# A change to a kernel

A Trainium2 kernel in raw Bass for eight cores. Each change is traced through the code before it is run; then its result is given, and at the end why.

## The reference

~~~python
import math
import jax, jax.numpy as jnp
from jax import lax
import numpy as np
D_MODEL = 1024
BATCH = 4
SEQ = 4096
DEPTH = 2
D_MIX = D_MODEL
N_MIXERS = 4
D_GROUP = D_MIX // N_MIXERS
HEADS_PER_MIXER = 4
HEAD_DIM = D_GROUP // HEADS_PER_MIXER
CHUNK = 128
CONF_KERNEL = 31
POOL_WINDOWS = (2, 4, 8, 16)
SHORT_KERNEL = 3
N_EXPERTS = 16
N_EXPERT_GROUPS = 4
EXPERTS_PER_GROUP = N_EXPERTS // N_EXPERT_GROUPS
TOP_K = 2
D_EXPERT = 512
D_IN_GMLP = 2 * D_GROUP
D_IN_CONF = 2 * D_GROUP
D_IN_POOL = D_GROUP
D_IN_SCONV = 3 * D_GROUP
D_IN = D_IN_GMLP + D_IN_CONF + D_IN_POOL + D_IN_SCONV
ALPHA = (2 * DEPTH) ** 0.25
BETA = (8 * DEPTH) ** -0.25
LN_EPS = 1e-5
RMS_EPS = 1e-6
kernel_name = "hybrid_gmlp_conformer_pool_shortconv_sharedrouter_moe"
def layer_norm(x, g, b):
    xf = x.astype(jnp.float32)
    mu = jnp.mean(xf, -1, keepdims=True)
    var = jnp.mean(jnp.square(xf - mu), -1, keepdims=True)
    y = (xf - mu) * lax.rsqrt(var + LN_EPS)
    return (y * g.astype(jnp.float32) + b.astype(jnp.float32)).astype(x.dtype)
def group_rms_norm(y, g):
    B_, S_, _ = y.shape
    yf = y.astype(jnp.float32).reshape(B_, S_, N_MIXERS, D_GROUP)
    yf = yf * lax.rsqrt(jnp.mean(jnp.square(yf), -1, keepdims=True) + RMS_EPS)
    return (yf.reshape(B_, S_, D_MIX) * g.astype(jnp.float32)).astype(y.dtype)
def causal_depthwise_conv(x, w):
    K, C = w.shape
    return lax.conv_general_dilated(
        x, w[:, None, :].astype(x.dtype), window_strides=(1,),
        padding=[(K - 1, 0)], dimension_numbers=('NWC', 'WIO', 'NWC'),
        feature_group_count=C)
def spatial_gating_mixer(z, ln_g, ln_b, w_s, b_s):
    u, v = jnp.split(z, 2, axis=-1)
    v = layer_norm(v, ln_g, ln_b)
    B_, S_, _ = v.shape
    v = v.reshape(B_, S_ // CHUNK, CHUNK, HEADS_PER_MIXER, HEAD_DIM)
    mask = jnp.tril(jnp.ones((CHUNK, CHUNK), dtype=bool))
    w = jnp.where(mask, w_s, 0).astype(v.dtype)
    s = jnp.einsum('hts,bnshd->bnthd', w, v) + b_s.T[:, :, None].astype(v.dtype)
    return u * s.reshape(B_, S_, D_GROUP)
def conformer_conv_mixer(z, dw_w, dw_b, ln_g, ln_b, pw):
    a, g = jnp.split(z, 2, axis=-1)
    h = a * jax.nn.sigmoid(g)
    h = causal_depthwise_conv(h, dw_w) + dw_b.astype(h.dtype)
    h = jax.nn.silu(layer_norm(h, ln_g, ln_b))
    return h @ pw
def multiscale_pool_mixer(z, w_grp, scale):
    B_, S_, _ = z.shape
    G = len(POOL_WINDOWS)
    zg = z.astype(jnp.float32).reshape(B_, S_, G, HEAD_DIM)
    csum = jnp.pad(jnp.cumsum(zg, axis=1), ((0, 0), (1, 0), (0, 0), (0, 0)))
    windows = jnp.array(POOL_WINDOWS, dtype=jnp.int32)
    t = jnp.arange(S_, dtype=jnp.int32)[:, None]
    lo_idx = jnp.maximum(t + 1 - windows, 0)
    window_sum = csum[:, 1:] - csum[:, lo_idx, jnp.arange(G)]
    count = jnp.minimum(t + 1, windows).astype(jnp.float32)
    pooled = (window_sum / count[None, :, :, None] - zg).astype(z.dtype)
    y = jnp.einsum('bsgd,gde->bsge', pooled, w_grp).reshape(B_, S_, D_GROUP)
    return y * scale
def short_gated_conv_mixer(z, conv_w):
    b_gate, c_gate, h = jnp.split(z, 3, axis=-1)
    return b_gate * causal_depthwise_conv(c_gate * h, conv_w)
def hybrid_mixer(x, w_in, gm_ln_g, gm_ln_b, gm_w_s, gm_b_s, cf_dw_w, cf_dw_b,
                 cf_ln_g, cf_ln_b, cf_pw, pool_w, pool_scale, sc_w, mix_norm_g, w_o):
    z = x @ w_in
    o1 = D_IN_GMLP
    o2 = o1 + D_IN_CONF
    o3 = o2 + D_IN_POOL
    z_a, z_b, z_c, z_d = z[..., :o1], z[..., o1:o2], z[..., o2:o3], z[..., o3:]
    y = jnp.concatenate([
        spatial_gating_mixer(z_a, gm_ln_g, gm_ln_b, gm_w_s, gm_b_s),
        conformer_conv_mixer(z_b, cf_dw_w, cf_dw_b, cf_ln_g, cf_ln_b, cf_pw),
        multiscale_pool_mixer(z_c, pool_w, pool_scale),
        short_gated_conv_mixer(z_d, sc_w),
    ], axis=-1)
    return group_rms_norm(y, mix_norm_g) @ w_o
def grouped_moe(x, router_w, router_b, w_gate, w_up, w_down):
    B_, S_, D = x.shape
    xt = x.reshape(-1, D)
    logits = (xt @ router_w).astype(jnp.float32)
    sel = logits + router_b.astype(jnp.float32)
    grp = sel.reshape(-1, N_EXPERT_GROUPS, EXPERTS_PER_GROUP)
    grp_score = lax.top_k(grp, TOP_K)[0].sum(-1)
    best = jnp.argmax(grp_score, axis=-1)
    in_group = (jnp.arange(N_EXPERTS) // EXPERTS_PER_GROUP)[None, :] == best[:, None]
    masked = jnp.where(in_group, sel, -jnp.inf)
    _, idx = lax.top_k(masked, TOP_K)
    gates = jax.nn.softmax(jnp.take_along_axis(logits, idx, axis=-1), axis=-1)
    dense_gates = (jax.nn.one_hot(idx, N_EXPERTS, dtype=jnp.float32) * gates[..., None]).sum(1)
    y = jnp.zeros(xt.shape, jnp.float32)
    for e in range(N_EXPERTS):
        h = jax.nn.silu(xt @ w_gate[e]) * (xt @ w_up[e])
        y = y + dense_gates[:, e:e + 1] * (h @ w_down[e]).astype(jnp.float32)
    return y.astype(x.dtype).reshape(B_, S_, D)
def setup_inputs(seed: int = 0) -> dict:
    key = jax.random.key(seed)
    ks = jax.random.split(key, 24)
    L = DEPTH
    def nrm(k, shape, scale):
        return jax.random.normal(k, shape, jnp.float32) * scale
    return {
        "x": nrm(ks[0], (BATCH, SEQ, D_MODEL), 1.0),
        "w_in": nrm(ks[1], (L, D_MODEL, D_IN), D_MODEL ** -0.5),
        "gm_ln_g": 1.0 + nrm(ks[2], (L, D_GROUP), 0.02),
        "gm_ln_b": nrm(ks[3], (L, D_GROUP), 0.02),
        "gm_w_s": nrm(ks[4], (L, HEADS_PER_MIXER, CHUNK, CHUNK), CHUNK ** -0.5),
        "gm_b_s": 1.0 + nrm(ks[5], (L, HEADS_PER_MIXER, CHUNK), 0.02),
        "cf_dw_w": nrm(ks[6], (L, CONF_KERNEL, D_GROUP), CONF_KERNEL ** -0.5),
        "cf_dw_b": nrm(ks[7], (L, D_GROUP), 0.02),
        "cf_ln_g": 1.0 + nrm(ks[8], (L, D_GROUP), 0.02),
        "cf_ln_b": nrm(ks[9], (L, D_GROUP), 0.02),
        "cf_pw": nrm(ks[10], (L, D_GROUP, D_GROUP), D_GROUP ** -0.5),
        "pool_w": nrm(ks[11], (L, len(POOL_WINDOWS), HEAD_DIM, HEAD_DIM), HEAD_DIM ** -0.5),
        "pool_scale": 1.0 + nrm(ks[12], (L, D_GROUP), 0.02),
        "sc_w": nrm(ks[13], (L, SHORT_KERNEL, D_GROUP), SHORT_KERNEL ** -0.5),
        "mix_norm_g": 1.0 + nrm(ks[14], (L, D_MIX), 0.02),
        "w_o": nrm(ks[15], (L, D_MIX, D_MODEL), BETA * D_MIX ** -0.5),
        "ln1_g": 1.0 + nrm(ks[16], (L, D_MODEL), 0.02),
        "ln1_b": nrm(ks[17], (L, D_MODEL), 0.02),
        "router_w": nrm(ks[18], (D_MODEL, N_EXPERTS), D_MODEL ** -0.5),
        "router_b": nrm(ks[19], (N_EXPERTS,), 0.01),
        "exp_w_gate": nrm(ks[20], (L, N_EXPERTS, D_MODEL, D_EXPERT), D_MODEL ** -0.5),
        "exp_w_up": nrm(ks[21], (L, N_EXPERTS, D_MODEL, D_EXPERT), D_MODEL ** -0.5),
        "exp_w_down": nrm(ks[22], (L, N_EXPERTS, D_EXPERT, D_MODEL), BETA * D_EXPERT ** -0.5),
        "ln2_g": 1.0 + nrm(ks[23], (L, D_MODEL), 0.02),
        "ln2_b": nrm(jax.random.fold_in(ks[23], 1), (L, D_MODEL), 0.02),
    }
def reference(x, w_in, gm_ln_g, gm_ln_b, gm_w_s, gm_b_s, cf_dw_w, cf_dw_b, cf_ln_g,
              cf_ln_b, cf_pw, pool_w, pool_scale, sc_w, mix_norm_g, w_o, ln1_g, ln1_b,
              router_w, router_b, exp_w_gate, exp_w_up, exp_w_down, ln2_g, ln2_b):
    for l in range(DEPTH):
        m = hybrid_mixer(x, w_in[l], gm_ln_g[l], gm_ln_b[l], gm_w_s[l], gm_b_s[l],
                         cf_dw_w[l], cf_dw_b[l], cf_ln_g[l], cf_ln_b[l], cf_pw[l],
                         pool_w[l], pool_scale[l], sc_w[l], mix_norm_g[l], w_o[l])
        x = layer_norm(ALPHA * x + m, ln1_g[l], ln1_b[l])
        f = grouped_moe(x, router_w, router_b, exp_w_gate[l], exp_w_up[l], exp_w_down[l])
        x = layer_norm(ALPHA * x + f, ln2_g[l], ln2_b[l])
    return x
~~~

## The kernel

This version passes the check below. Parts that the changes do not touch are left out, as marked.

~~~python
from contextlib import ExitStack
import numpy as np
import concourse.bass as bass
import concourse.mybir as mybir
from concourse.bass_utils import run_bass_kernel_spmd
F32 = mybir.dt.float32
BF16 = mybir.dt.bfloat16
I32 = mybir.dt.int32
U32 = mybir.dt.uint32
ALU = mybir.AluOpType
AF = mybir.ActivationFunctionType
AX = mybir.AxisListType
_DSZ = {F32: 4, BF16: 2, I32: 4, U32: 4}
L = 2
D = 1024
# ... lines 16 to 19 left out
T = TM + HALO
NT = T // 128
NE = 16
DE = 512
NB = 512
ALPHA = float((2 * L) ** 0.25)
LN_EPS = 1e-5
RMS_EPS = 1e-6
BLOCKS = [(0, 128), (128, 512), (640, 512), (1152, 512), (1664, 384), (2048, 128)]
XW = D + 4
# ... lines 30 to 45 left out
def _pair_positions():
    def place(want):
        want = list(want)
# ... lines 49 to 51 left out
        def perms(xs):
            if not xs:
                yield []
            for i in range(len(xs)):
                for rest in perms(xs[:i] + xs[i + 1:]):
                    yield [xs[i]] + rest
        for pos in perms(want):
            if all(even([pos[k] for k, pr in enumerate(PAIRS) if e in pr]) for e in range(4)):
                return pos
# ... lines 61 to 66 stand in the diff
        self.h = handle
        self.dtype = dtype
        self.whole = whole
        self.entries = {}
# ... lines 71 to 86 left out
class Tile:
    def __init__(self, pool):
        self.pool = pool
        self.seq = None
        self.first = None
        self.last = None
        self.slot = None
        self.left = 0
        self.hist = {}
    def __call__(self, f0=0, f1=None, p0=0, p1=None, fn=None, dt=None):
        pl = self.pool
        if f1 is None:
            f1 = pl.F
        if p1 is None:
            p1 = pl.P
        assert 0 <= f0 < f1 <= pl.F and 0 <= p0 < p1 <= pl.P, (pl.name, f0, f1, p0, p1)
        return Ref(self, p0, p1, f0, f1, fn)
class Ref:
    __slots__ = ("tile", "p0", "p1", "f0", "f1", "fn")
    def __init__(self, tile, p0, p1, f0, f1, fn):
# ... lines 107 to 111 left out
        self.fn = fn
    def v(self, fn):
        g = self.fn
        return Ref(self.tile, self.p0, self.p1, self.f0, self.f1, fn if g is None else (lambda ap: fn(g(ap))))
# ... lines 116 to 128 left out
    def ap(self):
        a = self.buf.h[self.p0:self.p1, self.f0:self.f1]
        return a if self.fn is None else self.fn(a)
def _ov(a, b):
    return a[0] < b[1] and b[0] < a[1] and a[2] < b[3] and b[2] < a[3]
def _cov(o, i):
# ... lines 135 to 141 stand in the diff
        self.e = eng
        self.ticket = 0
        self.seen = {}
LAT = 0.14
DMA_BW = 0.34e6
DMA_LAT = 2.0
class Prog:
    def __init__(self, nc, st):
# ... lines 150 to 156 left out
        self.engs = [self.pe, self.act, self.dve, self.pool, self.sp]
        self.ops = []
        self.sems = {}
        for E in self.engs:
# ... lines 161 to 164 left out
        for E, n in ((self.sp, 24), (self.pool, 24)):
            for k in range(n):
                key = "d_%s%d" % (E.name, k)
                self.sems[key] = st.enter_context(nc.semaphore(key))
# ... lines 169 to 173 left out
    def sbpool(self, name, n, F, dt=F32, P=128):
        p = Pool(name, P, F, dt)
        for k in range(n):
            h = self.st.enter_context(self.nc.sbuf_tensor("s_%s%d" % (name, k), [P, F], dt))
            p.slots.append(Buf(h, dt, False))
        p.free = [(0.0, k) for k in range(n)]
        return p
    def sb(self, name, F, dt=F32, P=128):
        return Tile(self.sbpool(name, 1, F, dt, P))
    def dram(self, name, parts):
        p = Pool(name, 1, parts, F32)
# ... lines 185 to 191 stand in the diff
        o.w = list(w)
        o.r = list(r)
        o.dur = dur
        o.idx = len(self.ops)
        o.prio = o.idx + self.prio_shift
# ... lines 197 to 202 stand in the diff
        o.end = 0.0
        self.ops.append(o)
# ... lines 205 to 211 stand in the diff
                    if (wr or x.tile.pool.whole) and _ov(box, b):
                        for q in p:
                            if wr or q.E is not o.E:
                                preds[q.idx] = q
            for x in o.w:
                b = x.box
                for (box, wr), p in x.tile.hist.items():
                    if _ov(box, b):
                        for q in p:
                            preds[q.idx] = q
            preds.pop(o.idx, None)
            o.npred = len(preds)
            for q in preds.values():
                q.succ.append(o)
# ... lines 226 to 231 left out
            for x in o.r:
                h = x.tile.hist
                k = (x.box, False)
                h.setdefault(k, []).append(o)
# ... lines 236 to 238 left out
            o.tiles = list(seen.values())
            for t in o.tiles:
                t.left += 1
                if t.seq is None:
                    t.seq = t.pool.n_tiles
                    t.pool.n_tiles += 1
                    t.first = o.idx
                t.last = o.idx
    def spares(self):
        pools = {}
        for o in self.ops:
            for t in o.tiles:
                pools.setdefault(id(t.pool), (t.pool, {}))[1][id(t)] = t
        for p, ts in pools.values():
            ev = []
            for t in ts.values():
                ev.append((t.first, 1))
                ev.append((t.last + 0.5, -1))
# ... lines 257 to 262 left out
            assert p.spare >= 0, (p.name, most, len(p.slots))
    def schedule(self):
        self.link()
        self.spares()
        ready = {E.name: [] for E in self.engs}
        for o in self.ops:
            if o.npred == 0:
                ready[o.E.name].append(o)
        efree = {E.name: 0.0 for E in self.engs}
        tab = None
        dma_free = 0.0
        order = []
        n = len(self.ops)
        while len(order) < n:
            best = None
            for E in self.engs:
                ef = efree[E.name]
                cand = None
                for o in ready[E.name]:
                    s = o.ready
                    ok = True
                    need = {}
# ... lines 285 to 314 left out
            for t in o.tiles:
                if t.slot is None:
# ... lines 317 to 322 left out
                    else:
                        p.next_seq += 1
                        while p.next_seq in p.given:
                            p.next_seq += 1
                            q = p.live.get(p.next_seq - 1)
                            if q is not None:
# ... lines 329 to 331 left out
            dur = o.dur
            if E is self.act and o.tab is not None:
                if tab is not None and o.tab != tab:
                    dur += 2.6
                tab = o.tab
            if o.kind == "d":
                efree[E.name] = s + dur
                st = max(s + dur, dma_free)
                dma_free = st + o.nbytes / DMA_BW
                end = dma_free + DMA_LAT
            else:
                end = s + dur
                efree[E.name] = end
                if o.kind == "r":
                    for e in o.engs:
                        efree[e.name] = max(efree[e.name], efree[e.name] + 0.15)
            o.end = end
            for t in o.tiles:
                t.left -= 1
                if end > (t.hist.get("end") or 0.0):
                    t.hist["end"] = end
                if t.left == 0:
                    p = t.pool
                    del p.live[t.seq]
                    if t.hist.get("early"):
                        p.early -= 1
                    p.free.append((t.hist["end"] + LAT, t.slot))
                    p.free.sort()
            for q in o.succ:
                lat = 0.0 if (q.E is E and o.kind == "c" and E is self.pe) else (0.06 if q.E is E else LAT)
                if end + lat > q.ready:
                    q.ready = end + lat
                q.npred -= 1
                if q.npred == 0:
                    ready[q.E.name].append(q)
            order.append(o)
        self.length = max(o.end for o in order)
        return order
    def stuck(self, ready):
        out = []
        for E in self.engs:
            for o in sorted(ready[E.name], key=lambda o: o.prio)[:2]:
                out.append((E.name, o.idx, [(t.pool.name, t.seq, t.pool.next_seq, len(t.pool.free)) for t in o.tiles
                                            if t.slot is None]))
        return out
    def region(self, fn, w, r, engs, dur=0.4, E=None):
        o = self.add(E or self.dve, fn, w, r, dur, "r")
        o.engs = engs
        return o
    def _wait(self, E, sk, val):
        if E.seen.get(sk, 0) >= val:
            return
        E.e.wait_ge(self.sems[sk], val)
        E.seen[sk] = val
    def emit(self, order):
        for o in order:
# ... lines 388 to 393 stand in the diff
                    if (wr or (x.buf.whole and (sk != E.name or o.kind == "r"))) and _ov(box, b) and need.get(sk, 0) < val:
                        need[sk] = val
            for x in o.w:
                b = x.box
                for (box, sk, wr), val in x.buf.entries.items():
                    if _ov(box, b):
                        if sk == E.name and E is self.pe and o.kind == "c":
                            continue
                        if need.get(sk, 0) < val:
                            need[sk] = val
            if dma:
# ... lines 405 to 407 left out
                if self.dcount[key]:
                    need[key] = max(need.get(key, 0), self.dcount[key])
            if o.kind == "r":
                def wait(engs=o.engs, need=need):
                    for e in engs:
                        for sk, val in need.items():
                            if e.seen.get(sk, 0) < val:
                                e.e.wait_ge(self.sems[sk], val)
                ins = o.fn(wait)
            else:
                for sk, val in need.items():
                    self._wait(E, sk, val)
                ins = o.fn(E.e)
            if dma:
                self.dcount[key] += 16
                ins.then_inc(self.sems[key], 16)
                sk, val = key, self.dcount[key]
            else:
# ... lines 426 to 431 stand in the diff
                if o.kind != "r":
                    for k in [k for k in ent if _cov(b, k[0])]:
                        del ent[k]
                ent[(b, sk, True)] = val
            for x in o.r:
                x.buf.entries[(x.box, sk, False)] = val
# ... lines 438 to 440 left out
def build(n_layers=L, stop=None):
    nc = bass.Bass("TRN2", target_bir_lowering=False)
    def din(name, shape):
        return nc.dram_tensor(name, list(shape), F32, kind="ExternalInput").ap()
    x_d = din("x", [T, D])
    cst_d = din("cst", [128, 352])
    hm_d = din("hm", [128, 2])
    rbb_d = din("rbb", [128, NE])
    pp_d = din("pp", [L, 128, NPP])
    bc3_d = din("bc3", [L, 128, 768])
    lnp_d = din("lnp", [L, 128, 4096])
    gmwT_d = din("gmwT", [L, 128, 512])
    pbd_d = din("pbd", [L, 256, 128])
    w_in_d = din("w_in", [L, D, 2048])
    w_o_d = din("w_o", [L, D, D])
    cf_pw_d = din("cf_pw", [L, 256, 256])
    rw_d = din("router_w", [D, NE])
    wg_d = din("exp_w_gate", [L, NE, D, DE])
    wu_d = din("exp_w_up", [L, NE, D, DE])
# ... lines 460 to 482 stand in the diff
        for k in range(8):
            h = st.enter_context(nc.psum_tensor("ps%d" % k, [128, 512], F32))
# ... lines 485 to 495 stand in the diff
        identb = pg.sb("identb", 128, BF16)
        uppb = pg.sb("uppb", 128, BF16)
        onesb = pg.sb("onesb", 128, BF16)
# ... lines 499 to 501 left out
        rwb = pg.sb("rwb", 8 * NE, BF16)
        ppb = pg.sbpool("ppb", 2, NPP)
        bc3p = pg.sbpool("bc3", 1, 768)
        pwbp = pg.sbpool("pwb", 1, 512, BF16)
        pbdp = pg.sbpool("pbd", 1, 256, BF16)
        wmp = pg.sbpool("wm", 1, 512, BF16)
        cntp = pg.sbpool("cnt", 2, NQ)
        gcntp = pg.sbpool("gcnt", 2, 4)
        spm = pg.sb("spm", NT)
        ovi = pg.sbpool("ovi", L, 4, I32)
        nspi = pg.sbpool("nspi", L, 1, I32)
        iota17 = pg.sb("iota17", NT)
        mark = st.enter_context(nc.sbuf_tensor("s_mark", [1, 60 * L], BF16))
# ... lines 515 to 544 left out
        def act(out, in_, func, bias=None, scale=None, n=None):
            kw = {}
            if bias is not None:
                kw["bias"] = bias
            if scale is not None:
# ... lines 550 to 553 left out
            pg.add(ACT, lambda e: e.activation(out=out.ap, in_=in_.ap, func=func,
                                               **{k: (a.ap if isinstance(a, Ref) else a) for k, a in kw.items()}),
                   [out], rr, d, tab=TABS.get(func))
        def val(s):
            return s.ap if isinstance(s, Ref) else s
        def dd(E, n, two):
            if E is POOL:
                return 0.15 + n * (0.0022 if two else 0.0013)
            return 0.13 + n * 0.0011
        def tt(E, out, a, b, op, n=None):
            pg.add(E, lambda e: e.tensor_tensor(out=out.ap, in0=a.ap, in1=b.ap, op=op), [out], [a, b],
                   dd(E, n or out.n, True))
        def ts(E, out, a, s1, op0, s2=None, op1=None, n=None):
            rr = [a] + [s for s in (s1, s2) if isinstance(s, Ref)]
            if op1 is None:
                fn = lambda e: e.tensor_scalar(out=out.ap, in0=a.ap, scalar1=val(s1), scalar2=None, op0=op0)
            else:
                fn = lambda e: e.tensor_scalar(out=out.ap, in0=a.ap, scalar1=val(s1), scalar2=val(s2), op0=op0, op1=op1)
            pg.add(E, fn, [out], rr, dd(E, n or out.n, False))
        def stt(out, a, s, b, op0, op1, n=None):
            rr = [a, b] + ([s] if isinstance(s, Ref) else [])
            pg.add(DVE, lambda e: e.scalar_tensor_tensor(out=out.ap, in0=a.ap, scalar=val(s), in1=b.ap, op0=op0, op1=op1),
                   [out], rr, dd(DVE, n or out.n, True) + 0.05)
        def cpy(E, out, in_, n=None):
            n = n or out.n
            if E is ACT:
                pg.add(E, lambda e: e.copy(out=out.ap, in_=in_.ap), [out], [in_], 0.2 + n * 0.00084)
            else:
# ... lines 582 to 589 stand in the diff
            pg.add(DVE, lambda e: e.bn_aggr(out=out.ap, in_=in_.ap), [out], [in_], 0.13)
        def rsum(out, in_, n):
            pg.add(DVE, lambda e: e.reduce_sum(out=out.ap, in_=in_.ap, axis=AX.X), [out], [in_], 0.07 + n * 0.00108)
        def rsq(out, in_, eps, scale=None):
            act(out, in_, AF.Ln, bias=eps, scale=scale)
            act(out, out, AF.Exp, scale=-0.5)
        dma(SP, cst(), cst_d, [cst()], [], 128 * 1408)
        for t, d_ in ((hm, hm_d), (rbb, rbb_d)):
            dma(SP, t(), d_, [t()], [], 8192)
        mset(DVE, ones(), 1.0)
        mset(DVE, onesb(), 1.0)
        mset(DVE, epsl(), LN_EPS)
        mset(DVE, epsr(), RMS_EPS)
# ... lines 603 to 614 stand in the diff
        inuse = [0]
        def newk():
            inuse[0] += 1
            return Tile(KP)
        def drop(n, most=11):
            inuse[0] -= n
            while stream and stream[0] is not None and inuse[0] < most:
                stream.pop(0)()
        def want_w_in(l, lw):
            lw.win = [None] * 4
            def piece(c):
# ... lines 626 to 631 stand in the diff
        def want_w_o(l, lw):
            lw.wo = [None] * 2
            def piece(c):
                t = newk()
                dma(POOL, t().v(lambda ap: ap.rearrange("p (k n) -> p k n", k=4)),
                    w_o_d[l, c * 512:(c + 1) * 512, :].rearrange("(k p) n -> p k n", p=128), [t()], lw.after, 128 * 4096 * 4)
# ... lines 638 to 654 stand in the diff
        def load_params(l, lw):
            lw.pp = Tile(ppb)
            lw.bc3 = Tile(bc3p)
            lw.pwb = Tile(pwbp)
            lw.pbd = Tile(pbdp)
            lw.wm = Tile(wmp)
            dma(SP, lw.pp(), pp_d[l], [lw.pp()], [], 128 * NPP * 4)
            dma(SP, lw.bc3(), bc3_d[l], [lw.bc3()], [], 128 * 768 * 4)
            wst = Tile(FP)
            dma(SP, wst(0, 512), gmwT_d[l], [wst(0, 512)], [], 128 * 2048)
            dma(POOL, lw.pwb().v(lambda ap: ap.rearrange("p (k n) -> p k n", k=2)),
                cf_pw_d[l].rearrange("(k p) n -> p k n", p=128), [lw.pwb()], [], 256 * 1024)
            dma(POOL, lw.pbd().v(lambda ap: ap.rearrange("p (k n) -> p k n", k=2)),
                pbd_d[l].rearrange("(k p) n -> p k n", p=128), [lw.pbd()], [], 256 * 512)
            tt(DVE, lw.wm().v(lambda ap: ap.rearrange("p (h t) -> p h t", h=4)),
               wst(0, 512).v(lambda ap: ap.rearrange("p (h t) -> p h t", h=4)),
               maskT.v(lambda ap: ap.rearrange("p (o t) -> p o t", o=1).to_broadcast([128, 4, 128])), ALU.mult, n=512)
# ... lines 672 to 680 stand in the diff
            for j in range(2):
                for k in range(31):
                    c = PP_DW + j * 31 + k
                    o = lw.dg[j](k * 128, (k + 1) * 128)
                    if k % 2:
                        ts(POOL, o, identb(), lw.pp(c, c + 1), ALU.mult, 0.0, ALU.add)
# ... lines 687 to 689 left out
        for a, c in zip(rsem, rsem[1:]):
            assert c.num == a.num + 1
        rswd = [st.enter_context(nc.semaphore("rw%d" % k)) for k in range(L)]
        osem = [[st.enter_context(nc.semaphore("og%d_%d" % (g, k))) for k in range(5)] for g in range(4 * L)]
        regs = [nc.alloc_registers("og%d" % k) for k in range(5)]
        ENGN = [E.name for E in pg.engs]
        def done(E=DVE):
            marks[0] += 1
            o = mark[0:1, marks[0] - 1:marks[0]]
            if E is ACT:
                return nc.scalar.copy(out=o, in_=onesb(0, 1, 0, 1).ap)
            return E.e.memset(o, 0.0)
        class Chain:
            def __init__(self, sems):
                self.sems = sems
                self.keys = [PE, ACT, DVE, "load", "store"]
# ... lines 706 to 708 left out
            def wait(self, E, k):
                if k >= 0 and self.seen.get((E.name, k), 0) < self.count[k]:
                    E.e.wait_ge(self.sems[k], self.count[k])
                    self.seen[(E.name, k)] = self.count[k]
            def do(self, E, fn, w, r, d=None):
                need = {}
                for lst, wr in ((r, False), (w, True)):
                    for t in lst:
                        for (k, kw), v in self.hist.setdefault(id(t), {}).items():
                            if (wr or kw or t.pool.whole) and not (E is PE and self.keys[k] is PE):
                                need[k] = max(need.get(k, 0), v)
                for k, v in need.items():
                    if self.seen.get((E.name, k), 0) < v:
# ... lines 722 to 725 left out
                ins = fn(E.e)
# ... lines 727 to 731 left out
        class Steps:
# ... lines 733 to 741 left out
            def wait(self, E, k, v):
                if self.seen.get((E.name, k), 0) < v:
                    E.e.wait_ge(self.sem(k), v)
                    self.seen[(E.name, k)] = v
            def do(self, E, fn, w, r, d=False):
                need = {}
# ... lines 748 to 771 left out
            def end(self, engs=None):
                engs = engs or pg.engs
# ... lines 774 to 776 left out
                nc.multi_engine_barrier([E.e.engine for E in engs], sems_to_clear=range(rsem[0].num, rsem[-1].num + 1))
        def spill_region(l, lw):
# ... lines 779 to 811 left out
            def tile_body(i):
                S = Steps()
                S.do(SP, lambda e: e.dma_start(out=x().ap, in_=xs_d[bass.ds(i + SPILL0, 128), :]), [x], [], True)
                gt, t1 = rt(0, 16), rt(16, 40)
# ... lines 816 to 867 left out
            def store_body(t):
# ... lines 869 to 876 left out
                for k, v in S.count.items():
                    S.wait(POOL, k, v)
                scatter_dma(l, x(0, D), rgi(16, 17))(POOL.e).then_inc(rswd[l], 16)
# ... lines 880 to 882 left out
            def expert_body(ex, gt):
                S = Steps()
                V = lambda fn, w_, r_: S.do(DVE, fn, w_, r_)
                def load(t, src_of):
                    for c in range(2):
                        sf_ = stg[c]
                        i_ = sf_().ap.bitcast(F32)
                        src, dst = src_of(c, i_)
# ... lines 891 to 921 left out
        def group_overflow(l, lw, g):
# ... lines 923 to 932 left out
            def load():
                xb, pt = Tile(BP), bank()
                def fn():
# ... lines 936 to 945 left out
            def up(e4, w):
# ... lines 947 to 949 left out
                def fn():
# ... lines 951 to 968 left out
                part(fn, [b0, b1, sg, hT] + ([go] if e4 == 0 else []), [wg(), wu(), to(), cst(), xo()], [PE, ACT, DVE], DVE)
            def down(e4, w):
# ... lines 971 to 973 left out
                def fn():
# ... lines 975 to 983 left out
                part(fn, [b0, b1, xo], [wd(), hT(), go()], [PE, DVE], DVE)
            def store():
                def fn():
# ... lines 987 to 996 left out
                    V(lambda e: e.tensor_tensor(out=go(24, 25).ap, in0=lw.gcn(g, g + 1).ap, in1=iota_p.ap, op=ALU.is_gt), [go], [])
                    V(lambda e: e.scalar_tensor_tensor(out=go(25, 26).ap, in0=xo(D + 2, D + 3).ap, scalar=-60000.0,
                                                       in1=go(24, 25).ap, op0=ALU.add, op1=ALU.mult), [go], [xo, go])
                    V(lambda e: e.tensor_scalar(out=go(25, 26).ap, in0=go(25, 26).ap,
                                                scalar1=60000.0 + (0 if l == L - 1 else HALO), scalar2=None, op0=ALU.add), [go], [go])
                    V(lambda e: e.tensor_copy(out=go(26, 27).ap.bitcast(I32), in_=go(25, 26).ap), [go], [go])
                    C.do(POOL, scatter_dma(l, xo(0, D), go(26, 27).v(lambda ap: ap.bitcast(I32))), [], [xo, go], "store")
                    C.wait(POOL, 4)
                w = [xo, go]
                def body(wait):
                    with nc.If_cmp(regs[g], 0, "IS_GT"):
                        wait()
                        fn()
                    return done(POOL)
                pg.region(body, [xo(), go(), (OUTD if l == L - 1 else SOD)(24 + g, 25 + g)],
                          [cst(), epsl(), lw.ln2(), lw.gcn(), ZD()], [DVE, ACT, POOL], 0.25, POOL)
            return load, up, down, store
        def load_counts(l, lw):
            gi = lw.gi
            engs = pg.engs
            def body(wait):
                wait()
                for g in range(4):
# ... lines 1020 to 1029 stand in the diff
        def make_xT(l, b, xs):
            t0, nb = BLOCKS[b]
            xT = newk()
            for r, x in enumerate(xs):
                xb = Tile(BP)
# ... lines 1035 to 1041 left out
        def win(lw, kc, c0, c1):
            t = lw.win[c0 // 512]
            c = c0 % 512
            return t(kc * 512 + c, kc * 512 + c + (c1 - c0))
        def zmm(lw, bk, xT, nb, col0):
            for kc in range(8):
                mm(bk(0, nb), win(lw, kc, col0, col0 + 128), xT(kc * nb, (kc + 1) * nb), kc == 0, kc == 7)
        def G_tile(lw, xT, nb, r, y):
            c0 = r * 128
            puv = bank()
            for kc in range(8):
                mm(puv(), xT(kc * nb + c0, kc * nb + c0 + 128), lw.win[0](kc * 512, (kc + 1) * 512), kc == 0, kc == 7)
# ... lines 1054 to 1061 left out
            vb = Tile(GB)
# ... lines 1063 to 1077 left out
            yb = Tile(GB)
# ... lines 1079 to 1084 left out
        def rms_group(lw, yf, nb, gcol, y, c0, sqscale=None):
            p = bank()
            for j in range(2):
                sq = Tile(FP)
                act(sq(0, nb), yf[j], AF.Square, scale=sqscale[j] if sqscale else None)
                mm(p(0, nb), ones(), sq(0, nb), j == 0, j == 1, f32=True)
            ve = Tile(FP)
# ... lines 1092 to 1260 left out
        def router(l, b, lg, xs, cnt_in, gc_in):
            nt = len(xs)
# ... lines 1263 to 1265 left out
            i0 = BLOCKS[b][0] // 128
# ... lines 1267 to 1303 left out
            cnt = Tile(cntp)
# ... lines 1305 to 1314 left out
            gb = ohb(n24, n24 + n4)
# ... lines 1316 to 1327 left out
            gcn = Tile(gcntp)
# ... lines 1329 to 1335 left out
            t1 = sc(12, 12 + nt)
# ... lines 1337 to 1381 left out
        def moe_layer(l, lw, more):
# ... lines 1383 to 1397 left out
            def expert(g, e4, tiles, w, between):
# ... lines 1399 to 1404 left out
                for fc in range(4):
# ... lines 1406 to 1418 left out
                    sg = Tile(FP)
# ... lines 1420 to 1449 left out
            lw.ln2 = load_lnp(l, 1)
# ... lines 1451 to 1453 left out
            for g in range(4):
# ... lines 1455 to 1458 left out
                for e4 in range(4):
                    w = lw.ex[g * 4 + e4]
                    assert None not in w
# ... lines 1462 to 1465 left out
                    drop(3)
# ... lines 1467 to 1478 left out
            drop(4)
            spill_region(l, lw)
            stream and stream.pop(0)
            drop(0, 7)
        def mixer_layer(l, lw):
            last = l == L - 1
# ... lines 1485 to 1490 stand in the diff
            mset(DVE, spm(), 0.0)
            for b, (t0, nb) in enumerate(BLOCKS):
                so = last and b == 0
# ... lines 1494 to 1528 stand in the diff
                st_.nb = nb
                if so:
                    continue
# ... lines 1532 to 1542 stand in the diff
            cpy(DVE, lw.gi(), gcn())
            s = Tile(SMP)
            rsum(s(0, 1), spm(), NT)
            p = bank()
# ... lines 1547 to 1551 left out
        dma(POOL, rwb(), rw_d.rearrange("(p k) n -> p (k n)", k=8), [rwb()], [], 128 * 512)
        lws = [W() for _ in range(L)]
        for l, lw in enumerate(lws):
            lw.after = []
            lw.ex = [None] * NE
            want_w_in(l, lw)
            stream.append(None)
            want_w_o(l, lw)
            stream.append(None)
            for e in range(NE):
                want_expert(l, lw, e)
        for l, lw in enumerate(lws):
            nx = lws[l + 1] if l + 1 < L else None
            mixer_layer(l, lw)
            def more(l=l, nx=nx):
                if nx is not None:
                    load_params(l + 1, nx)
            moe_layer(l, lw, more)
            if nx is not None:
                load_diag(nx)
                nx.ln1 = load_lnp(l + 1, 0)
                ts(POOL, nx.ln1(), nx.ln1(), ALPHA, ALU.mult, 0.0, ALU.add, n=2048)
# ... lines 1574 to 1602 left out
def kernel(x, w_in, gm_ln_g, gm_ln_b, gm_w_s, gm_b_s, cf_dw_w, cf_dw_b, cf_ln_g, cf_ln_b, cf_pw, pool_w,
# ... lines 1604 to 1607 left out
    pp = np.zeros((L, 128, NPP), np.float32)
# ... lines 1609 to 1664 left out
~~~

## The check

Each version is built for the chip and then run in the instruction-level simulator with its race detector on. The run must end, and the outputs must be finite and agree with the reference within bounds. A version can fail by a data race, a semaphore race, a deadlock, NaN or inf, wrong values, a read of memory that it has not written, or a refusal by the build. The simulator fills memory that was never written with NaN and refuses most reads of bytes that still belong to an earlier tile.

## Change 1, to the kernel above

~~~diff
--- before.py
+++ after.py
@@ -61,6 +61,7 @@
         return None
     return place((0, 2, 4, 5, 6, 10)), place((3, 7, 8, 9, 11, 13))
 POSA, POSB = _pair_positions()
+PRE = (4, 6, 8, 10, 11, 13, 14, 15)
 NPOS = 14
 class Buf:
     def __init__(self, handle, dtype, whole):
@@ -135,7 +136,7 @@
     return o[0] <= i[0] and i[1] <= o[1] and o[2] <= i[2] and i[3] <= o[3]
 class Op:
     __slots__ = ("E", "fn", "w", "r", "dur", "idx", "npred", "succ", "ready", "kind", "nbytes", "newt", "tiles", "tab",
-                 "end", "prio", "engs")
+                 "end", "prio", "engs", "deps", "sk", "val")
 class Eng:
     def __init__(self, name, eng):
         self.name = name
@@ -185,7 +186,7 @@
         p.slots.append(Buf(None, F32, False))
         p.free = [(0.0, 0)]
         return Tile(p)
-    def add(self, E, fn, w=(), r=(), dur=0.1, kind="c", nbytes=0, tab=None):
+    def add(self, E, fn, w=(), r=(), dur=0.1, kind="c", nbytes=0, tab=None, deps=()):
         o = Op()
         o.E = E
         o.fn = fn
@@ -197,6 +198,7 @@
         o.kind = kind
         o.nbytes = nbytes
         o.tab = tab
+        o.deps = list(deps)
         o.succ = []
         o.npred = 0
         o.ready = 0.0
@@ -205,7 +207,7 @@
         return o
     def link(self):
         for o in self.ops:
-            preds = {}
+            preds = {q.idx: q for q in o.deps}
             for x in o.r:
                 b = x.box
                 for (box, wr), p in x.tile.hist.items():
@@ -388,6 +390,9 @@
             E = o.E
             dma = o.kind == "d"
             need = {}
+            for q in o.deps:
+                if need.get(q.sk, 0) < q.val:
+                    need[q.sk] = q.val
             for x in o.r:
                 b = x.box
                 for (box, sk, wr), val in x.buf.entries.items():
@@ -426,6 +431,7 @@
                 E.ticket += 1
                 ins.then_inc(self.sems[E.name], 1)
                 sk, val = E.name, E.ticket
+            o.sk, o.val = sk, val
             for x in o.w:
                 ent = x.buf.entries
                 b = x.box
@@ -460,23 +466,24 @@
     wd_d = din("exp_w_down", [L, NE, DE, D])
     xs_d = nc.dram_tensor("xs_rows", [NROWS, XW], F32).ap()
     x1_d = nc.dram_tensor("x1_rows", [T, D], F32).ap()
+    bw_d = nc.dram_tensor("bw", [L, NE, 3, 128, 4096], BF16).ap()
     out_d = nc.dram_tensor("out", [TM, D], F32, kind="ExternalOutput").ap()
     with ExitStack() as st:
         pg = Prog(nc, st)
         PE, ACT, DVE, POOL, SP = pg.pe, pg.act, pg.dve, pg.pool, pg.sp
         KP = pg.sbpool("k", 11, 4096, BF16)
         XP = pg.sbpool("x", 9, XW)
-        FP = pg.sbpool("f", 11, 544)
+        FP = pg.sbpool("f", 15, 544)
         HP = pg.sbpool("h", 4, 544, BF16)
-        BP = pg.sbpool("b", 3, 1024, BF16)
+        BP = pg.sbpool("b", 2, 1024, BF16)
         TP = pg.sbpool("t", 1, 1024, BF16)
         XO = pg.sbpool("xo", 1, XW)
         GO = pg.sbpool("go", 1, 32)
         GP = pg.sbpool("g", 5, 256)
-        GB = pg.sbpool("gb", 4, 256, BF16)
+        GB = pg.sbpool("gb", 2, 256, BF16)
         SMP = pg.sbpool("sm", 12, 32)
         LP = pg.sbpool("lp", 1, 2048)
-        RP = pg.sbpool("r", 10, 96)
+        RP = pg.sbpool("r", 6, 96)
         RBP = pg.sbpool("rb", 2, 112, BF16)
         PSP = Pool("ps", 128, 512, F32, True)
         PSP.names = []
@@ -485,11 +492,12 @@
             PSP.slots.append(Buf(h, F32, True))
         PSP.free = [(0.0, k) for k in range(8)]
         IXP = pg.sbpool("ix", 2, 32, U32)
-        YP = pg.sbpool("y", 3, 2048, BF16)
+        YP = pg.sbpool("y", 2, 2048, BF16)
         OUTD = pg.dram("outd", 40)
         XSD = pg.dram("xsd", 32)
         SOD = pg.dram("sod", 40)
         ZD = pg.dram("zd", 32)
+        BWD = [pg.dram("bwd%d" % l, NE * 3) for l in range(L)]
         cst = pg.sb("cst", 352)
         hm = pg.sb("hm", 2)
         rbb = pg.sb("rbb", NE)
@@ -582,8 +590,8 @@
                 pg.add(E, lambda e: e.tensor_copy(out=out.ap, in_=in_.ap), [out], [in_], dd(E, n, False))
         def mset(E, out, v):
             pg.add(E, lambda e: e.memset(out.ap, v), [out], [], 0.1 + out.n * 0.001)
-        def dma(E, out, in_, w, r, nbytes):
-            pg.add(E, lambda e: e.dma_start(out=val(out), in_=val(in_)), w, r, 1.0 if E is POOL else 0.08, "d", nbytes)
+        def dma(E, out, in_, w, r, nbytes, deps=()):
+            pg.add(E, lambda e: e.dma_start(out=val(out), in_=val(in_)), w, r, 1.0 if E is POOL else 0.08, "d", nbytes, deps=deps)
         def bns(out, in_, n=None):
             pg.add(DVE, lambda e: e.bn_stats(out=out.ap, in_=in_.ap), [out], [in_], 0.1 + (n or in_.n) * 0.00115)
         def bna(out, in_):
@@ -603,12 +611,12 @@
         cpy(DVE, identb(), identf)
         tt(DVE, uppb(), maskT, identf, ALU.subtract)
         cpy(DVE, iota17(), cst(300, 300 + NT))
-        def zero_rows(after):
-            zt = Tile(XP)
-            mset(POOL, zt(), 0.0)
+        def zero_rows(deps):
+            zt = Tile(XO)
+            mset(DVE, zt(), 0.0)
             dma(SP, x1_d[0:HALO, :], zt(0, D), [ZD(31, 32)], [zt(0, D)], 128 * D * 4)
             for q in range(NQ + 5):
-                dma(SP, xs_d[q * 128:(q + 1) * 128, :], zt(), [ZD(q, q + 1)], [zt()] + after, 128 * XW * 4)
+                dma(SP, xs_d[q * 128:(q + 1) * 128, :], zt(), [ZD(q, q + 1)], [zt()], 128 * XW * 4, deps=deps)
         class W:
             pass
         stream = []
@@ -626,6 +634,7 @@
                 t = newk()
                 dma(POOL, t().v(lambda ap: ap.rearrange("p (k n) -> p k n", k=8)),
                     w_in_d[l, :, c * 512:(c + 1) * 512].rearrange("(p k) n -> p k n", k=8), [t()], [], 128 * 4096 * 4)
+                t.load = pg.ops[-1]
                 lw.win[c] = t
             for c in range(4):
                 stream.append(lambda c=c: piece(c))
@@ -638,17 +647,35 @@
                 lw.wo[c] = t
             for c in range(2):
                 stream.append(lambda c=c: piece(c))
+        def expert_src(l, e, k):
+            if k < 2:
+                return (lambda ap: ap.rearrange("p (c n) -> p c n", c=2),
+                        (wg_d, wu_d)[k][l, e].rearrange("(p c k) n -> p c (k n)", c=2, k=4))
+            return (lambda ap: ap.rearrange("p (k n) -> p k n", k=4),
+                    wd_d[l, e].rearrange("(k p) n -> p k n", p=128))
+        def copy_ahead(l, e, k):
+            deps = pg.ops[-1:]
+            if l == 0:
+                deps = deps + zeroed[-1:]
+            v, src = expert_src(l, e, k)
+            dma(POOL, v(bw_d[l, e, k]), src, [BWD[l](e * 3 + k, e * 3 + k + 1)], [], 128 * 4096 * 6, deps=deps)
+        zeroed = []
+        ahead = []
+        ticks = [0]
+        def tick(l):
+            ticks[0] += 1
+            if ahead and ticks[0] % 2 == 0:
+                copy_ahead(l, *ahead.pop(0))
         def want_expert(l, lw, e):
             lw.ex[e] = [None] * 3
             def piece(k):
                 t = newk()
-                if k < 2:
-                    o = t().v(lambda ap: ap.rearrange("p (c n) -> p c n", c=2))
-                    src = (wg_d, wu_d)[k][l, e].rearrange("(p c k) n -> p c (k n)", c=2, k=4)
+                if e in PRE:
+                    b_ = BWD[l](e * 3 + k, e * 3 + k + 1)
+                    dma(SP, t(), bw_d[l, e, k], [t()], [b_], 128 * 4096 * 2)
                 else:
-                    o = t().v(lambda ap: ap.rearrange("p (k n) -> p k n", k=4))
-                    src = wd_d[l, e].rearrange("(k p) n -> p k n", p=128)
-                dma(POOL, o, src, [t()], lw.after, 128 * 4096 * 4)
+                    v, src = expert_src(l, e, k)
+                    dma(POOL, t().v(v), src, [t()], lw.after, 128 * 4096 * 4)
                 lw.ex[e][k] = t
             for k in range(3):
                 stream.append(lambda k=k: piece(k))
@@ -672,9 +699,9 @@
             for j in range(2):
                 tt(DVE, lw.pp(PP_PG + j, PP_PG + j + 1), lw.pp(PP_PSC + j, PP_PSC + j + 1),
                    lw.pp(PP_MG + 2 + j, PP_MG + 3 + j), ALU.mult)
-        def load_lnp(l, which):
+        def load_lnp(l, which, after=()):
             t = Tile(LP)
-            dma(SP, t(), lnp_d[l, :, which * 2048:(which + 1) * 2048], [t()], [], 128 * 8192)
+            dma(SP, t(), lnp_d[l, :, which * 2048:(which + 1) * 2048], [t()], list(after), 128 * 8192)
             return t
         def load_diag(lw):
             lw.dg = [newk(), newk()]
@@ -1020,10 +1047,10 @@
                     nc.regs_load(regs[g], gi(g, g + 1, 0, 1).ap)
                 return done()
             pg.region(body, [], [gi()], engs)
-        def load_x(l, i):
+        def load_x(l, i, deps):
             x = Tile(XP)
             if l == 0:
-                dma(SP, x(0, D), x_d[i * 128:(i + 1) * 128, :], [x(0, D)], [], 128 * 4096)
+                dma(SP, x(0, D), x_d[i * 128:(i + 1) * 128, :], [x(0, D)], [], 128 * 4096, deps=deps)
             else:
                 dma(SP, x(0, D), x1_d[i * 128:(i + 1) * 128, :], [x(0, D)], [SOD(), ZD()], 128 * 4096)
             return x
@@ -1485,6 +1512,8 @@
             st_ = State()
             st_.h = st_.z = st_.c = None
             st_.nb = 0
+            ahead.extend((e, k) for e in PRE for k in range(3))
+            ticks[0] = 1
             cnt, gcn = Tile(cntp), Tile(gcntp)
             mset(DVE, cnt(), 0.0)
             mset(DVE, gcn(), 0.0)
@@ -1494,35 +1523,51 @@
                 end = b == len(BLOCKS) - 1
                 nt = nb // 128
                 i0 = t0 // 128
-                xs = [load_x(l, i0 + r) for r in range(nt)]
+                xs = ahead_x if b else [load_x(l, i0, [])]
+                if b == 0 and l == 0:
+                    drop(0, 4)
                 xT = make_xT(l, b, xs)
                 if b == 0:
                     if l == 0:
                         load_params(0, lw)
-                        drop(0, 5)
                         lw.after = [lw.win[3]()]
                         load_diag(lw)
                         stream.pop(0)
                         drop(0, 9)
-                        lw.ln1 = load_lnp(0, 0)
+                        lw.ln1 = load_lnp(0, 0, lw.after)
                         ts(POOL, lw.ln1(), lw.ln1(), ALPHA, ALU.mult, 0.0, ALU.add, n=2048)
-                        zero_rows(lw.after)
                         lw.after = []
                     stream.pop(0)
                 if b:
                     drop(0, 10)
+                if not end:
+                    t1, n1 = BLOCKS[b + 1]
+                    deps = [lw.win[1].load] if l == 0 and b == 0 else pg.ops[-1:]
+                    ahead_x = [load_x(l, t1 // 128 + r, deps) for r in range(n1 // 128)]
+                    if l == 0 and b == 1:
+                        zero_rows(pg.ops[-1:])
+                        zeroed.append(pg.ops[-1])
+                        cnt, gcn = router(0, 0, *held, cnt, gcn)
                 ys = None
                 if not so:
                     ys = [Tile(YP), Tile(YP)]
                     for r in range(nt):
                         G_tile(lw, xT, nb, r, ys[0])
+                        if b:
+                            tick(l)
                 if end:
                     drop(1, 10)
                 C_section(lw, xT, nb, st_, None if so else YV(ys[0], 2 * nb), so)
+                if b:
+                    tick(l)
                 if end:
                     drop(3, 10)
                 P_section(lw, xT, nb, st_, ys and ys[1], t0 == HALO, so)
+                if b:
+                    tick(l)
                 S_section(lw, xT, nb, st_, ys and ys[1], so)
+                if b:
+                    tick(l)
                 drop(1, 9 if end else 10)
                 if end:
                     drop(2, 9)
@@ -1532,11 +1577,17 @@
                 lg = Tile(RP)
                 for r in range(nt):
                     O_tile(lw, nb, r, ys, xs[r])
+                    if b:
+                        tick(l)
                 if end:
                     drop(2, 7)
                 for r in range(nt):
                     A_tile(lw, xs[r], lg, r)
-                cnt, gcn = router(l, b, lg, xs, cnt, gcn)
+                if l == 0 and b == 0:
+                    held = lg, xs
+                else:
+                    cnt, gcn = router(l, b, lg, xs, cnt, gcn)
+            assert not ahead
             ts(DVE, valid(), cnt(), iota_p, ALU.is_gt)
             lw.gcn = gcn
             lw.gi = Tile(ovi)
~~~

### Trace

1. The diff, hunk by hunk.
   - `PRE`: eight expert numbers.
   - `Op`, `add`, `link`, `emit`: `deps` become predecessors and waits; each op keeps `sk`, `val`.
   - Tensor `bw_d`, bf16 DRAM `[L, NE, 3, 128, 4096]`.
   - Pools: FP 11 to 15, BP 3 to 2, GB 4 to 2, RP 10 to 6, YP 3 to 2; `BWD` gives one DRAM tracker per layer.
   - `dma` takes `deps`.
   - `zero_rows`: its tile moves from XP to XO, its memset from POOL to DVE.
   - `t.load` on w_in tiles; `expert_src`, `copy_ahead`, `tick`; `want_expert` reads `bw_d` on SP for PRE.
   - `load_lnp` takes `after`, `load_x` takes `deps`.
   - Mixer loop: x loads one block ahead, early `drop(0, 4)`, router of layer 0 block 0 deferred to block 1, ticks.

2. SBUF bytes per partition. FP grows by 4 × 544 × 4 = 8704. BP gives back 2048, GB 2 × 512 = 1024, RP 4 × 384 = 1536, YP 4096: together 8704. Net growth is zero, so the space is what it was. `BWD` buffers have no handle.

3. Do the `deps` waits hold? `emit` does `need[q.sk] = q.val`, and `o.sk, o.val = sk, val` is set after the increment of every op. `preds = {q.idx: q for q in o.deps}` makes the schedule place q first, so q's fields exist. Every dep names an op already in `pg.ops`, so no cycle arises from the edges themselves. For a DMA dep, `val` is the full `dcount` after `+= 16`. A key's reuse first waits for its earlier count by `need[key] = max(..., self.dcount[key])`, so two DMAs never fill one count together; that is the hazard the Trainium skill's DMA page warns of for a shared semaphore. The new slots are in `__slots__`.

4. Shapes and legality of `copy_ahead`. For k < 2, `wg_d[l, e]` is `[1024, 512]`; "(p c k) n -> p c (k n)" with c=2, k=4 gives `[128, 2, 2048]`, and `bw_d[l, e, k]` split by c=2 gives the same. For k = 2, `[512, 1024]` gives `[128, 4, 1024]`, and the target split by k=4 matches. The copy casts fp32 to bf16 and is issued on POOL; the Trainium skill's DMA page ties casts to SWDGE. The reload is bf16 to bf16 on SP, so it needs no cast. The flat `[128, 4096]` row holds what the old direct load put in `t()`.

5. Are all 24 pieces copied before `assert not ahead`? `ticks[0] = 1` at layer start. Each block with b ≥ 1 ticks nt (G) + 3 (C, P, S) + nt (O). With nt = 4, 4, 4, 3, 1 that is 11 + 11 + 11 + 9 + 5 = 47. The counter runs 2 to 48; its even values are 24. PRE × 3 = 24. The list empties on the very last O tick of block 5. In layer 1 the `continue` at b = 0 skips no counted tick. The assert holds exactly.

6. Can a reload be added before its copy? Stream order is w_in, None, w_o, None, experts 0 to 15. Expert 4 is the first PRE member, behind 12 pieces of experts 0 to 3. `drop` adds a K tile only while `inuse < most` with most ≤ 11, so at most 11 K tiles count as in use in the mixer; piece 13 cannot be reached before `moe_layer`. There the copies already stand in `pg.ops`. The reader lists `b_` and the writer lists the same box f = e*3+k, so `link` and `emit` order them. Layers have separate `BWD[l]` and `bw_d[l]`, so layer 1 overwrites nothing.

7. The x prefetch against nine XP slots. At layer 0, block 1: block 0 holds 1 for `held`, block 1 holds 4, block 2's prefetch takes 4: 9 of 9. Moving the zero tile to XO keeps a tenth away. Could the zero spare deadlock? Block 2's loads depend on the op before them, and zero rows depend on the last of these loads. Router 0 follows, and its scatter frees block 0's slot. Nothing in that chain needs a tenth slot. Block 3's four loads come in block 2, with 4 + 4 = 8 live. Block 5's single load comes with 3 + 1. Layer 1 begins with 1 + 4.

8. Names in the loop. `ahead_x` is bound at b = 0 because `end` is false there. `lw.win[1].load` needs w_in pieces: `drop(0, 4)` with `inuse` 0 runs pieces 0 to 3 and stops at 4 in use, before `make_xT` adds the fifth. `load_diag` makes 7, `drop(0, 9)` adds both w_o pieces, and the following `stream.pop(0)` removes a None, as before. `held` is set at the end of block 0 and used in block 1 before the router of block 1, so `cnt` and `gcn` chain in block order.

9. Zeroed rows against scatter. `zero_rows` now stands just ahead of the first `router` call, whose scatters are hidden. If they read `ZD` as the region code does, program order serves it: every `ZD` write precedes the first router. The memset covers `zt()`, all XW columns, before the SP DMAs list `zt()` as read. The later `group_overflow` use of XO takes the single slot after those reads. `zeroed` is filled in block 1 before the first tick, so the slice is nonempty.

10. Smaller pools. YP: `ys` needs two per block and block n's O tiles precede block n+1's G tiles in program order; two slots suffice, with less overlap. GB: the printed G_tile takes `vb` and `yb`, two. BP: one `xb` per row in `make_xT`. RP: `held` adds one lg, but no other lg is live when router 0 runs, so the peak is that of an ordinary router call. That router's RP count lies in lines left out; `spares` would assert on a larger peak. Tiles take slots in first-write order, and reduced slots only delay the next tile while earlier ones still progress.

11. Neighbours. POOL may stall on a copy's dep, but the order is one global list in which the dep stands earlier. SP's reload stalls only for a POOL copy that needs no K slot. `load_lnp(0, 0, lw.after)` adds a read of `win[3]`, written by an earlier load.

12. Weighing. No fault was followed to a failure. The riskiest new access is the SP read of `bw_d`, closed by the matching `BWD` box and the 47-tick count; the remaining doubt is the RP, GB and BP peaks in unseen lines. The forecast is that the version passes.

Verdict before the run: it passes the check (chance of passing: 80 in 100).

### Result

The version passed the check. It also gave the right result on a Trainium2 chip.

## Why change 1 passed

A near version produced NaN or inf:

~~~text
NonfiniteError: bw has 524288 nan elements, 100%
~~~

From that version to this one:

~~~diff
--- before.py
+++ after.py
@@ -1514,4 +1514,5 @@
             st_.nb = 0
             ahead.extend((e, k) for e in PRE for k in range(3))
+            ticks[0] = 1
             cnt, gcn = Tile(cntp), Tile(gcntp)
             mset(DVE, cnt(), 0.0)
@@ -1587,4 +1588,5 @@
                 else:
                     cnt, gcn = router(l, b, lg, xs, cnt, gcn)
+            assert not ahead
             ts(DVE, valid(), cnt(), iota_p, ALU.is_gt)
             lw.gcn = gcn
~~~

The place that could most easily have broken is the tick count that must issue 24 copies into `bw_d` per layer. A copy goes out only on even `ticks[0]`, and blocks 1 to 5 give 11 + 11 + 11 + 9 + 5 = 47 ticks. With `ticks[0] = 1` at the head of the layer the values run 2 to 48, so 24 are even, matching 8 experts of `PRE` times 3 pieces.

Without that line, layer 0 counts 1 to 47 and has only 23 even values. The last entry, expert 15 piece 2, stays in `ahead`. Layer 1 counts 48 to 94, 24 even values: it pops the leftover first, as `copy_ahead(1, 15, 2)`, then 23 of its own, so layer 1's region is whole and only `bw_d[0, 15, 2]` stays unwritten.

That is 128 × 4096 = 524288 elements, the number in the message. `want_expert` added that reload with no writer before it, and unwritten memory is NaN. The deciding rule comes from the code's count and the check's NaN fill. `assert not ahead` stops a layer that ends with a copy owed. The near version on a chip: not run.

The trace in hindsight. Step 5 decided it: 47 ticks, values 2 to 48, 24 even, 24 pieces, and `assert not ahead` met exactly. Step 6 adds that no `PRE` reload is queued before its copy.

Step 11 is false in "SP's reload stalls only for a POOL copy": the reload also writes `t()`, a tile from `newk()`, so it waits for that slot's earlier users, and for its own semaphore key's earlier count through `self.dcount[key]`.

The byte sum of 8704, the XP peak of 9 and the stream order recount correctly. Step 9 rested on hidden scatters, and step 10 on the left-out lines of the router and `G_tile`; the pass settles their doubts about the RP, GB and BP peaks. Step 10's "Tiles take slots in first-write order" is too strong: `while p.next_seq in p.given` and `p.early -= 1` show that this scheduler can give a tile its slot ahead of its turn.

To carry over. When a change spreads a fixed list of copies over a counter with a parity test, count the ticks of each pass and the counter's starting parity in every layer, and check that the list is empty before its consumers are queued.
